# A change to a kernel

A Trainium2 kernel in raw Bass. Each change is traced through the code before it is run; then its result is given, and at the end why.

## The inputs

From the reference program:

~~~python
D_MODEL = 1024
BATCH = 1
SEQ = 256
DEPTH = 2
N_MIXERS = 2
N_A = (DEPTH + 1) // 2
N_B = DEPTH // 2
LRU_WIDTH = D_MODEL
N_LRU_BLOCKS = 4
LRU_BLOCK = LRU_WIDTH // N_LRU_BLOCKS
CONV_WIDTH = 4
LRU_C = 8.0
A_MIN = 0.9
A_MAX = 0.999
HEAD_DIM = 64
N_HEADS = D_MODEL // HEAD_DIM
Q_BLOCK = 128
D_FF = int(math.ceil(8 * D_MODEL / 3 / 256)) * 256
RMS_EPS = 1e-6
DEPTH_2 = 1
MOBA_HEADS = 8
MOBA_HEAD_DIM = 64
MOBA_BLOCK = 256
MOBA_TOPK = 3
MOBA_Q_CHUNK = 64
DIFF_HEADS = 4
DIFF_HEAD_DIM = 64
ATTN_Q_BLOCK = 128
ROPE_THETA = 10000.0
N_GROUPS = 4
EXPERTS_PER_GROUP = 8
N_EXPERTS = N_GROUPS * EXPERTS_PER_GROUP
EXPERT_TOPK = 2
D_EXPERT = 512
NORM_EPS = 1e-6
NEG_INF = -1e30
MOBA_WIDTH = MOBA_HEADS * MOBA_HEAD_DIM
DIFF_QK_WIDTH = DIFF_HEADS * 2 * DIFF_HEAD_DIM
DIFF_V_WIDTH = DIFF_HEADS * 2 * DIFF_HEAD_DIM
_SEGMENTS = (MOBA_WIDTH, MOBA_WIDTH, MOBA_WIDTH, DIFF_QK_WIDTH, DIFF_QK_WIDTH, DIFF_V_WIDTH, D_MODEL, D_MODEL)
IN_WIDTH = sum(_SEGMENTS)
def setup_inputs(seed=0):
    out = dict(first_inputs(seed))
    for name, value in second_inputs(seed + 1).items():
        if name != "x":
            out[name + "_2"] = value
    return out
def setup_inputs(seed=0):
    import zlib
    import numpy as np
    out = dict(_drawn_inputs(seed))
    spreads = {}
    factors = {'lru_gate_b': 8.0,
     'b_ada_2': 3.224,
     'norm1_g_2': 8.0,
     'lambda_q1_2': 8.0,
     'lambda_k1_2': 8.0,
     'lambda_k2_2': 8.0,
     'diff_subln_g_2': 8.0,
     'norm2_g_2': 5.242,
     'b_group_2': 7.684,
     'b_expert_2': 8.0,
     'final_g_2': 2.949}
    for name, (base, spread) in spreads.items():
        noise = np.random.default_rng([zlib.crc32(name.encode()), seed]).standard_normal(out[name].shape)
        drawn = base * np.exp(spread * noise) if base else spread * noise
        out[name] = jnp.asarray(drawn.astype(out[name].dtype))
    for name, factor in factors.items():
        out[name] = (out[name] * factor).astype(out[name].dtype)
    return out
~~~

## The kernel

This version passes the check below. Parts that the changes do not touch are left out, as marked.

~~~python
from contextlib import ExitStack
import numpy as np
import concourse.bass as bass
from concourse import mybir
F32 = mybir.dt.float32
F32R = mybir.dt.float32r
BF16 = mybir.dt.bfloat16
I32 = mybir.dt.int32
ALU = mybir.AluOpType
ACT = mybir.ActivationFunctionType
AX_X = mybir.AxisListType.X
P = 128
SEQ = 256
D = 1024
KC = D // P
TC = SEQ // P
# ... lines 17 to 20 left out
HD = 64
N_EXP, N_GRP, GRP = 32, 4, 8
D_EXP = 512
EC = D_EXP // P
SLOTS = 2 * SEQ
SC = SLOTS // P
WIN = 64
SLOT_PAD = SLOTS + WIN
EPS = 1e-6
SCALE = HD ** -0.5
NEG = -1e30
LAM_INIT = 0.2
HALF = KC // 2
C_ID, C_AFTER, C_BEFORE, C_ONES, C_ROT, C_STICK, C_NEG = 0, 128, 256, 384, 512, 640, 1024
# ... lines 35 to 40 stand in the diff
         + ["q0", "q1", "k0", "k1", "v0", "v1", "wo0", "wo1"] + [f"ffn1_{i}" for i in range(FFN_STEPS)]
         + ["qm", "km", "vm", "qd", "kd", "vd", "gm0", "gm1", "gd0", "gd1", "pm", "pd", "out0", "out1"])
RING = [n for n in UNITS if not n.startswith("ffn")]
PLACES = 3
UNIT = 4096
FFN_UNIT = 6144
MATRIX = 4096
# ... lines 48 to 50 left out
EXP_LN_TABLE = 6
# ... lines 52 to 63 left out
             "gm0": "gm1", "gm1": "gm3", "gd0": "gd1", "gd1": "gd3", "pm": "ym3", "pd": "yd3"}
def summed_by(name):
    return SUMMED.index(name) + 1
# ... lines 67 to 73 stand in the diff
        def sem(name):
            return ctx.enter_context(nc.semaphore(name))
        with nc.sbuf_tensor("parts", [P, 3 * MATRIX], F32R) as parts:
            pass
# ... lines 78 to 80 left out
        xT = sb("xT", [P, KC, SEQ])
        with nc.sbuf_tensor("big_parts", [P, 2048 + 9728], F32R) as big_parts:
            pass
        with nc.sbuf_tensor("big_half", [P, 2 * (2048 + 9728)], BF16) as big_half:
            pass
# ... lines 86 to 97 stand in the diff
        before = cst[:, C_BEFORE:C_BEFORE + P]
        ones = cst[:, C_ONES:C_ONES + P]
        rot = cst[:, C_ROT:C_ROT + P]
        not_before = cst[:, C_STICK:C_STICK + P]
        minus_ones = cst[:, C_STICK + P:C_STICK + 2 * P]
        negm = cst[:, C_NEG:C_NEG + 384]
        iota8 = cst[:, C_IOTA:C_IOTA + GRP]
        row_no = cst[:, C_ROW:C_ROW + 1]
        def flat(lo, n):
            return big[:, lo:lo + n]
        def fm(lo, k=KC):
            return flat(lo, k * SEQ).rearrange("p (k t) -> p k t", k=k)
        hT = fm(0)
        WORK = 2048
# ... lines 112 to 134 left out
        TMP = WORK + 8192
        rope = flat(TMP, 512)
        rope_t = flat(TMP + 512, 512)
        rope_u = flat(TMP + 1024, 512)
        ada_place = [wbuf[:, at:at + UNIT].rearrange("p (j f) -> p j f", j=ADA_GROUP) for at in (2 * MATRIX, 3 * MATRIX + FFN_UNIT)]
        c_row = wbuf[:, 6 * MATRIX - D:6 * MATRIX]
# ... lines 141 to 147 stand in the diff
        spread = flat(10752, 1024).rearrange("p (j t) -> p j t", j=2)
        slot_bc, weight_bc = flat(9728, 512), flat(10240, 512)
        diag_g = flat(10752, KC * P).rearrange("p (k j) -> p k j", k=KC)
        xw = [flat(2048 + i * KC * WIN, KC * WIN).rearrange("p (k s) -> p k s", k=KC) for i in range(EXPERT_SLOTS)]
        xw_more = flat(3584, KC * WIN).rearrange("p (k s) -> p k s", k=KC)
        silE, hidE = flat(4096, 256), flat(4352, 256)
        hidT = flat(4608, 2 * P).rearrange("p (j s) -> p j s", j=2)
        yE = [flat(512 * q, 512) for q in range(2)]
        comb = [flat(1024 + 256 * q, SEQ) for q in range(2)]
# ... lines 157 to 163 stand in the diff
        a_loaded = [sem(f"a_loaded{i}") for i in range(3)]
        fi_loaded = [sem(f"fi_loaded{i}") for i in range(2)]
        fo_loaded = [sem(f"fo_loaded{i}") for i in range(2)]
        unit_summed = sem("unit_summed")
        ada_loaded = [sem(f"ada_loaded{i}") for i in range(2)]
        ada_used = sem("ada_used")
        gates_in = sem("gates_in")
        const_in, cols_in, x_in, rope_in, route_in = (sem(n) for n in ("const_in", "cols_in", "x_in", "rope_in", "route_in"))
        slotno_in = sem("slotno_in")
        lam_in = sem("lam_in")
        tile_done = sem("tile_done")
        evac = [sem(f"evac{b}") for b in range(4)]
        ones_ready, c_in, silu_c = sem("ones_ready"), sem("c_in"), sem("silu_c")
        x_ready = sem("x_ready")
        sq_done, sum_done, ms_done, root_done = (sem(n) for n in ("sq_done", "sum_done", "ms_done", "root_done"))
        h_part, h_ready = sem("h_part"), sem("h_ready")
        dve_ch, act_ch = sem("dve_ch"), sem("act_ch")
        sp8_ready = sem("sp8_ready")
        conv_done, tanh_done, tanh_kept, mult_done, gelu_done, y_done = (
            sem(n) for n in ("conv_done", "tanh_done", "tanh_kept", "mult_done", "gelu_done", "y_done"))
        ffn_g, ffn_gu, ffn_silu, ffn_hid, ffn_hid_hi, ffn_hid_lo = (
            sem(n) for n in ("ffn_g", "ffn_gu", "ffn_silu", "ffn_hid", "ffn_hid_hi", "ffn_hid_lo"))
        fh_hi, fh_lo, fg_hi, fg_lo, fu_hi, fu_lo, fd_hi, fd_lo = (
            sem(n) for n in ("fh_hi", "fh_lo", "fg_hi", "fg_lo", "fu_hi", "fu_lo", "fd_hi", "fd_lo"))
        mask_ready_half = sem("mask_ready_half")
        z_done, soft_done, sp_done, suf_done, w_done, o_done, o_evac = (
            sem(n) for n in ("z_done", "soft_done", "sp_done", "suf_done", "w_done", "o_done", "o_evac"))
        mod_ready = sem("mod_ready")
        roped = sem("roped")
        s_done, s_max, p_exp, p_norm, t_done, pt_evac, av_done, av_evac = (
            sem(n) for n in ("s_done", "s_max", "p_exp", "p_norm", "t_done", "pt_evac", "av_done", "av_evac"))
# ... lines 195 to 200 stand in the diff
            sem(n) for n in ("htok_pe", "htok_ev", "pick_ready", "spread_ready", "gather_pe", "gather_ev", "spread_pe", "spread_ev"))
        info_ready = sem("info_ready")
        gu_loaded = [sem(f"gu_loaded{i}") for i in range(EXPERT_SLOTS)]
        d_loaded = [sem(f"d_loaded{i}") for i in range(EXPERT_SLOTS)]
        def steps(name):
            return [sem(f"{name}_first"), sem(f"{name}_more")]
# ... lines 207 to 213 stand in the diff
        def unit_view(name):
            at = RING.index(name) % PLACES * UNIT
            v = ring_a[:, at:at + UNIT]
# ... lines 217 to 278 left out
        def window(start, w):
            at = nc.s_assert_within(start + w * WIN, 0, SLOTS, skip_runtime_bounds_check_because="w * WIN is less than the expert's slots, which end by SLOTS, or w is 0")
# ... lines 281 to 293 left out
        def _(sp):
            sp.dma_start(xT[:], a["x"].rearrange("p (k t) -> p k t", k=KC)).then_inc(x_in, 16)
            def load_unit(name):
# ... lines 297 to 300 left out
                dst = unit_view(name)
# ... lines 302 to 370 left out
            sp.wait_ge(stored, 16 * TC)
        @block.gpsimd
        def _(pool):
            wait_used(pool, f"ffn0_{FFN_STEPS - 1}")
            pool.dma_start(c_row, a["c_2"].to_broadcast([P, D])).then_inc(c_in, 16)
            for u in range(ADA_UNITS):
# ... lines 377 to 387 stand in the diff
                n_more, before_more = more_windows(pool, e)
                with pool.If(n_more > 0), pool.Fori(0, n_more) as w:
                    nc.gpsimd.tensor_copy(xw_more, xs[:, :, window(start, w + 1)]).then_inc(xw_ready[1], 1)
                    pool.wait_ge(more_done, before_more + w + 1)
                pool.wait_ge(gu_done[0], e + 1)
                nc.gpsimd.tensor_copy(xw[s], xs[:, :, window(start, 0)]).then_inc(xw_ready[0], 1)
# ... lines 394 to 398 left out
            pool.wait_ge(spread_ev, 2)
            for k in range(KC):
                ins = nc.gpsimd.tensor_scalar(diag_g[:, k], ident, col(R_FIN + k, 1), None, ALU.mult)
            ins.then_inc(diag_ready, 1)
        @block.scalar
        def _(act):
            n_chain = [0]
            def link(ins):
                n_chain[0] += 1
                ins.then_inc(act_ch, 1)
                act.wait_ge(act_ch, n_chain[0])
            def norm_square(n):
                for b in range(4):
                    if n:
                        act.wait_ge(x_ready, 4 * (n - 1) + b + 1)
                    elif b == 0:
                        act.wait_ge(x_in, 16)
                    nc.scalar.activation((hT if n else square_0)[:, 2 * b:2 * b + 2], xT[:, 2 * b:2 * b + 2], ACT.Square).then_inc(sq_done, 1)
            def norm_root(n):
                act.wait_ge(ms_done, n + 1)
                nc.scalar.activation(rstd[:], rstd[:], ACT.Sqrt).then_inc(root_done, 1)
            def norm_shift(n, shift):
                for k in range(KC):
                    act.wait_ge(h_part, KC * (n - 3) + k + 1)
                    nc.scalar.activation(hT[:, k], hT[:, k], ACT.Identity, bias=ada[:, shift + k:shift + k + 1]).then_inc(h_ready, 1)
# ... lines 424 to 453 left out
            for n in range(4):
                for g in range(2):
                    name = f"gate{n}_{g}"
                    wait_tile(act, name)
                    for d in range(2):
                        m = 2 * n + d
                        dst = (rg, ib)[g][:, m]
# ... lines 461 to 467 left out
                hf = n // 2
# ... lines 469 to 560 left out
            act.wait_ge(mod_ready, 4)
            nc.scalar.activation(small[:, 300:302], small[:, 298:300], ACT.Exp).then_inc(mod_ready, 1)
            def expo(s):
# ... lines 564 to 566 left out
                nc.scalar.activation(p[:, 128:384], p[:, 128:384], ACT.Exp, bias=small[:, m + 1:m + 2],
                                     accum_out=small[:, t + 1:t + 2]).then_inc(p_exp, 1)
            def pt_copy(u):
# ... lines 570 to 572 left out
                nc.scalar.activation(ptb[u % 2], ps[:, 6, 0:384], ACT.Copy).then_inc(pt_evac, 1)
            def av_copy(u):
                act.wait_ge(av_done, u + 1)
                dst = qm[:, u // 2] if u < 8 else qd[:, u - 8]
                nc.scalar.activation(dst, ps[:, 7, 0:256], ACT.Copy).then_inc(av_evac, 1)
            def gate(name, dst):
                wait_tile(act, name)
                nc.scalar.activation(dst, bank(name), ACT.Sigmoid).then_inc(evac_sem(name), 1)
# ... lines 581 to 592 left out
                if u >= 8 or u % 2 == 1:
                    av_copy(u)
            act.wait_ge(av_evac, 8)
# ... lines 596 to 604 stand in the diff
                                           bias=small[:, 96 + c:97 + c], accum_out=small[:, 110 + c:111 + c])
# ... lines 606 to 621 stand in the diff
                nc.scalar.activation(silE, ps[:, 0, 0:256], ACT.Silu).then_inc(silu_done[q], 1)
                act.wait_ge(down_done[q], count + 1)
                nc.scalar.activation(yE[q], ps[:, 2, :], ACT.Copy).then_inc(y_ev[q], 1)
            nc.scalar.activation(small[:, 388:389], ones[:, 0:1], ACT.Silu)
            nc.scalar.nop().then_inc(y_ev[0], 1)
# ... lines 627 to 637 left out
            for c in range(TC):
                act.wait_ge(fin_pe, 2 * c + 1)
                nc.scalar.activation(otok[:, c, 0:512], ps[:, 2 * c, :], ACT.Identity, scale=small[:, 392 + c:393 + c]).then_inc(fin_ev[c], 1)
        @block.vector
        def _(dve):
            n_chain = [0]
            def link(ins):
                n_chain[0] += 1
                ins.then_inc(dve_ch, 1)
                dve.wait_ge(dve_ch, n_chain[0])
            def norm_scale(n, gains, done=h_part, after=lambda k: None):
                dst = xT if done is x_ready else hT
                dve.wait_ge(sum_done, n + 1)
                nc.vector.tensor_scalar(rstd[:], ps[:, SUM_BANK[n], 0:SEQ], 1.0 / D, EPS, ALU.mult, ALU.add).then_inc(ms_done, 1)
                dve.wait_ge(root_done, n + 1)
                link(nc.vector.reciprocal(rstd[:], rstd[:]))
                for k in range(KC):
                    ins = nc.vector.scalar_tensor_tensor(out=dst[:, k], in0=xT[:, k], scalar=gains(k), in1=rstd[:], op0=ALU.mult, op1=ALU.mult)
                    if done is not x_ready or k % 2 == 1:
                        ins.then_inc(done, 1)
                    after(k)
# ... lines 659 to 680 left out
            def subtract(lo, whole, hi, hi_sem, count, done):
# ... lines 682 to 793 left out
            def ada_product(u, j):
                w, at = ada_place[u % 2][:, j], ADA_GROUP * u + j
# ... lines 796 to 899 left out
            link(nc.vector.tensor_scalar(flat(0, 1024), ps[:, 4:6, :].rearrange("p b n -> p (b n)"), 1.0 / P, EPS, ALU.mult, ALU.add))
            nc.vector.nop().then_inc(oms_done, 1)
            dve.wait_ge(oroot_done, 1)
            link(nc.vector.reciprocal(flat(0, 1024), flat(0, 1024)))
# ... lines 904 to 914 stand in the diff
                wait_evac(dve, f"ym{i}")
                g2 = gd[:, 2 * i:2 * i + 2]
                nc.vector.tensor_tensor(g2, bank(f"yd{i}").rearrange("p (k t) -> p k t", k=2), g2, ALU.mult).then_inc(evac_sem(f"yd{i}"), 1)
                wait_evac(dve, f"yd{i}")
                nc.vector.tensor_tensor(gm[:, 2 * i:2 * i + 2], gm[:, 2 * i:2 * i + 2], g2, ALU.add).then_inc(merged_ready, 1)
            def gated_residual(at, bank0):
                for k in range(KC):
                    ins = nc.vector.scalar_tensor_tensor(out=xT[:, k], in0=ps[:, bank0 + k // 2, (k % 2) * 256:(k % 2 + 1) * 256],
                                                         scalar=ada[:, at + k:at + k + 1], in1=xT[:, k], op0=ALU.mult, op1=ALU.add)
                    if k % 2 == 1:
# ... lines 925 to 995 stand in the diff
            link(V.tensor_tensor_scan(sm(128, 32), cst[:, C_ONES:C_ONES + 32], sm(96, 32), 0.0, ALU.mult, ALU.add))
            link(V.tensor_tensor(sm(128, 32), sm(128, 32), sm(96, 32), ALU.subtract))
# ... lines 998 to 1014 stand in the diff
                dve.wait_ge(silu_done[q], count + 1)
                V.tensor_tensor(hidE, silE, ps[:, 0, 256:512], ALU.mult).then_inc(hid_done[q], 1)
                dve.wait_ge(hidT_pe[q], count + 1)
# ... lines 1018 to 1021 left out
                ins.then_inc(comb_ready[q], 1)
                dve.wait_ge(comb_ready[q], 2 * count + (1 if q else 2))
                V.tensor_tensor(comb[q], comb[q], comb_t[q], ALU.add).then_inc(comb_ready[q], 1)
# ... lines 1025 to 1033 left out
            V.tensor_scalar(small[:, 390:392], ps[:, 0, 0:TC], 1.0 / D, EPS, ALU.mult, ALU.add).then_inc(fin_ms, 1)
# ... lines 1035 to 1041 left out
        def _(pe):
            mm = nc.tensor.matmul
            def norm_sums(n):
                for k in range(KC):
                    if k % 2 == 0:
                        pe.wait_ge(sq_done, 4 * n + k // 2 + 1)
                    ins = mm(ps[:, SUM_BANK[n], 0:SEQ], ones, (hT if n else square_0)[:, k], start=(k == 0), stop=(k == KC - 1))
                ins.then_inc(sum_done, 1)
# ... lines 1050 to 1054 left out
            def wait_rows(i, k):
                pe.wait_ge(h_ready, KC * i + k + 1)
# ... lines 1057 to 1157 left out
            def scores(c):
# ... lines 1159 to 1164 left out
                for lo, hi, ks, q0 in ((0, 256, 0, 0), (256, 384, P, P)):
                    for h in range(2):
                        rows = slice(h * HD, (h + 1) * HD)
# ... lines 1168 to 1219 left out
            def softmax_scores(s):
                q, k = (qm, km) if s < 8 else (qd, kd)
                c, lo = (s % 8) // 2, (s % 2) * HD
# ... lines 1223 to 1246 left out
            for u in range(12):
# ... lines 1248 to 1273 left out
                mm(b[:, 128:256], v1, pt[:, 256:384], start=False, stop=True, skip_group_check=True).then_inc(av_done, 1)
            pe.wait_ge(osq_done, 1)
            for i in range(4):
                ins = mm(ps[:, 4 + i // 2, (i % 2) * 256:(i % 2 + 1) * 256], ones, fm(0, 4)[:, i], start=True, stop=True)
            ins.then_inc(osum_done, 1)
# ... lines 1279 to 1284 stand in the diff
                product_pair(f"yd{i}", unit_view("pd"), 2 * i, 4, qd)
            for u in range(2):
                wait_unit(pe, f"out{u}")
# ... lines 1288 to 1324 stand in the diff
                for j in range(HALF):
                    for h in range(2):
                        at = HALF * h + j
                        ins = mm(ps[:, 4 + at // 2, (at % 2) * SEQ:(at % 2 + 1) * SEQ], yE[q][h * WIN:(h + 1) * WIN, j * P:(j + 1) * P], comb[q][h * WIN:(h + 1) * WIN, :],
                                 start=(start and at % 2 == 0), stop=stop, skip_group_check=True)
                return ins
            def pe_window(q, count, s, loads, between):
# ... lines 1332 to 1334 left out
                for k in range(KC):
                    for h in range(2):
                        at = ps[h * WIN:(h + 1) * WIN, 0, :].rearrange("p (m f) -> p m f", m=2)
# ... lines 1338 to 1351 left out
            def expert(e, s, loads):
                def combine_previous():
                    pe.wait_ge(y_ev[0], e + 1)
                    pe.wait_ge(comb_ready[0], 2 * e + 1)
                    combine(0)
                n_more, before_more = more_windows(pe, e)
                with pe.If(n_more > 0), pe.Fori(0, n_more) as w:
                    pe.wait_ge(y_ev[0], e + 1)
                    pe_window(1, before_more + w, s, loads, lambda: None)
                    pe.wait_ge(y_ev[1], before_more + w + 1)
                    pe.wait_ge(comb_ready[1], 2 * (before_more + w) + 2)
# ... lines 1363 to 1370 stand in the diff
            for e in range(N_EXP - N_EXP % EXPERT_SLOTS, N_EXP):
                expert(e, e % EXPERT_SLOTS, e // EXPERT_SLOTS + 1)
            pe.wait_ge(y_ev[0], N_EXP + 1)
            pe.wait_ge(comb_ready[0], 2 * N_EXP + 1)
# ... lines 1375 to 1381 stand in the diff
            pe.wait_ge(diag_ready, 1)
            pe.wait_ge(fin_ms, 1)
            for c in range(TC):
# ... lines 1385 to 1413 left out
_INS = ["x", "mix_norm", "ffn_norm", "final_norm", "lru_w_in", "lru_b_in", "lru_conv_w", "lru_conv_b", "lru_gate_w", "lru_gate_b",
# ... lines 1415 to 1418 left out
_ROWS_A = ["mix_norm", "ffn_norm", "lru_b_in", "lru_conv_w", "lru_conv_b", "lru_gate_b", "lru_lambda", "lru_b_out", "final_norm"]
_ROWS_B = ["norm1_g_2", "norm2_g_2", "final_g_2", "b_ada_2", "diff_subln_g_2"]
_ROUTE = ["w_group_2", "w_expert_2"]
_ROW_VALUES = ["b_group_2", "b_expert_2", "lambda_q1_2", "lambda_k1_2", "lambda_q2_2", "lambda_k2_2"]
def kernel(**inputs):
# ... lines 1424 to 1426 left out
    arrays, aps = {}, {}
    given = {name: np.ascontiguousarray(inputs[name]) for name in _INS if name not in _ROWS_A + _ROWS_B + _ROUTE + _ROW_VALUES}
    given["columns"] = np.ascontiguousarray(np.concatenate([np.asarray(inputs[name]).reshape(-1, P) for name in _ROWS_A + _ROWS_B]).T)
    given["x"] = np.ascontiguousarray(np.asarray(inputs["x"])[0].T.reshape(KC, P, SEQ).transpose(1, 0, 2).reshape(P, KC * SEQ))
# ... lines 1431 to 1443 stand in the diff
~~~

## The check

Each version is built for the chip and then run in the instruction-level simulator with its race detector on. The run must end, and the outputs must be finite and agree with the reference within bounds. A version can fail by a data race, a semaphore race, a deadlock, NaN or inf, wrong values, a read of memory that it has not written, or a refusal by the build. The simulator fills memory that was never written with NaN and refuses most reads of bytes that still belong to an earlier tile. The race detector takes semaphore waits and drains, with what follows from them, as order. Queue order serves between TensorE's matmuls and transposes, except in the row-tile case below; on another engine it does not order a compute instruction's write after an earlier compute instruction's read, whatever the distance. It also counts as data races, when nothing orders them, two engines on one PSUM bank and 32-partition quadrant, reads included; two matmuls from different row tiles of one tiling mode into one bank and quadrant; and two Pool instructions in which different Q7 cores both read or both write the same 16 partitions, the cores being counted from each operand's start partition. A wait on an engine's compute instruction covers its earlier compute instructions. Most reads of SBUF or PSUM bytes last written under another tensor's name are refused, padding included.

## Change 1, to the kernel above

~~~diff
--- before.py
+++ after.py
@@ -35,6 +35,7 @@
 C_IOTA = 1408
 C_ROW = C_IOTA + GRP
 N_CONST = C_ROW + 1
+N_ROUTE = N_GRP + N_EXP
 R_MIX, R_FFN, R_BIN, R_CW, R_CB, R_GB, R_LAM, R_BOUT, R_FIN1, N_ROWS_A = 0, 16, 32, 48, 80, 88, 104, 112, 120, 128
 R_N1, R_N2, R_FIN, R_ADA, R_SUB, N_ROWS_B = 0, 8, 16, 24, 72, 73
 UNITS = (["rec0", "rec1", "gates", "gb0", "gb1", "lo0", "lo1"] + [f"ffn0_{i}" for i in range(FFN_STEPS)]
@@ -67,7 +68,7 @@
 ADA_UNITS = 12
 ADA_GROUP = 4
 ADA_EARLY = 10
-def program(nc, a, out):
+def program(nc, a, mod_dram, out):
     with ExitStack() as ctx:
         def sb(name, shape, dt=F32):
             return ctx.enter_context(nc.sbuf_tensor(name, shape, dt))
@@ -86,12 +87,17 @@
         big = sb("big", [P, 2048 + 9728])
         cst = sb("cst", [P, N_CONST])
         cols = sb("cols", [P, N_ROWS_A + N_ROWS_B])
+        with nc.sbuf_tensor("rstd_half", [P, 2 * SEQ], BF16) as count_half:
+            pass
         rstd = sb("rstd", [P, SEQ])
         ada = sb("ada", [P, 48])
         gain = sb("gain", [P, 2, KC])
         small = sb("small", [P, 400])
         bias36 = sb("bias36", [P, N_GRP + N_EXP])
         info = sb("info", [1, 3 * N_EXP], I32)
+        turned_mod = cols[:, R_CW:R_CW + 2 * KC]
+        both_parts = small[:, 324:324 + N_ROUTE]
+        before_half, ones_half, mask_half = count_half[:, 0:P], count_half[:, P:2 * P], count_half[:, 2 * P:2 * P + 2 * N_EXP]
         ps = ctx.enter_context(nc.psum_tensor("ps", [P, 8, 512], F32))
         ident = cst[:, C_ID:C_ID + P]
         after = cst[:, C_AFTER:C_AFTER + P]
@@ -141,7 +147,10 @@
         pbuf = [flat(TMP + 384 * i, 384) for i in range(2)]
         ptb = [flat(TMP + 768 + 384 * i, 384) for i in range(2)]
         h2tok = flat(2048, 2048).rearrange("p (c f) -> p c f", c=TC)
-        pick = flat(4096, 1024).rearrange("p (c s) -> p c s", c=TC)
+        h2_part = [big_parts[:, lo:lo + 2048].rearrange("p (c f) -> p c f", c=TC) for lo in (0, 2048)]
+        pick = big_parts[:, 4096:5120].rearrange("p (c s) -> p c s", c=TC)
+        part_logits = flat(9728, SEQ)
+        zero_half = big_half[:, 2 * 10752:2 * 10752 + 512]
         slot_no = flat(5120, SLOTS)
         pick_t = flat(5632, SLOTS)
         xs = flat(5120, KC * SLOT_PAD).rearrange("p (k s) -> p k s", k=KC)
@@ -157,7 +166,7 @@
         comb_t = [flat(1536 + 256 * q, SEQ) for q in range(2)]
         row_slot, row_slot_t = flat(4864, SEQ // WIN * N_EXP), flat(1536, SEQ // WIN * N_EXP)
         otok = flat(2048, 2048).rearrange("p (c f) -> p c f", c=TC)
-        w_route = flat(WORK + 9728 - KC * 36, KC * 36).rearrange("p (k n) -> p k n", k=KC)
+        w_route, route_t = (flat(TMP + 512 * i, KC * WIN).rearrange("p (k n) -> p k n", k=KC) for i in range(2))
         def col(row, table=0):
             i = row + (N_ROWS_A if table else 0)
             return cols[:, i:i + 1]
@@ -195,6 +204,9 @@
         osq_done, osum_done, oms_done, oroot_done, on_ready = (
             sem(n) for n in ("osq_done", "osum_done", "oms_done", "oroot_done", "on_ready"))
         merged_ready = sem("merged_ready")
+        mod_stored, mod_turned, route_sum, route_shift = (sem(n) for n in ("mod_stored", "mod_turned", "route_sum", "route_shift"))
+        part_done, part_ev, row_sq, half_ms, row_rstd, logit_read, zero_ready, h2_hi, h2_lo = (
+            sem(n) for n in ("part_done", "part_ev", "row_sq", "half_ms", "row_rstd", "logit_read", "zero_ready", "h2_hi", "h2_lo"))
         logit_done, gexp_done, gmax_done, e2_done, m2_ready, mask_ready, pos_done = (
             sem(n) for n in ("logit_done", "gexp_done", "gmax_done", "e2_done", "m2_ready", "mask_ready", "pos_done"))
         htok_pe, htok_ev, pick_ready, spread_ready, gather_pe, gather_ev, spread_pe, spread_ev = (
@@ -207,7 +219,7 @@
         xw_ready, gu_done, silu_done, hid_done, hidT_pe, hidT_ev, down_done, y_ev, comb_ready = (
             steps(n) for n in ("xw_ready", "gu_done", "silu_done", "hid_done", "hidT_pe", "hidT_ev", "down_done", "y_ev", "comb_ready"))
         more_done = sem("more_done")
-        first_zero, diag_ready = sem("first_zero"), sem("diag_ready")
+        rows_end, diag_ready = sem("rows_end"), sem("diag_ready")
         y2_done, fin_sum, fin_ms, fin_root, fin_rstd, fin_pe, stored = (
             sem(n) for n in ("y2_done", "fin_sum", "fin_ms", "fin_root", "fin_rstd", "fin_pe", "stored"))
         fin_ev = [sem(f"fin_ev{c}") for c in range(TC)]
@@ -377,11 +389,21 @@
                 if u >= 2:
                     pool.wait_ge(ada_used, u - 1)
                 pool.dma_start(ada_place[u % 2], a["w_ada_2"][:, ADA_GROUP * u:ADA_GROUP * (u + 1), :]).then_inc(ada_loaded[u % 2], 16)
+            pool.wait_ge(mod_ready, 2)
+            for v, at in enumerate((gain[:, 1], ada[:, 24:32])):
+                pool.dma_start(mod_dram[v].rearrange("(k p) -> p k", p=P), at, allow_slow_non_contiguous=True).then_inc(mod_stored, 16)
+            pool.wait_ge(mod_stored, 32)
+            pool.dma_start(turned_mod.rearrange("p (v k) -> p v k", v=2), mod_dram.rearrange("v (p k) -> p v k", k=KC)).then_inc(mod_turned, 16)
             pool.wait_ge(av_done, 12)
             pool.dma_start(w_route, a["w_route"].rearrange("p (k n) -> p k n", k=KC)).then_inc(route_in, 16)
             pool.wait_ge(x_ready, 4 * 6)
             pool.dma_start(slot_no, a["slot_numbers"]).then_inc(slotno_in, 16)
-            pool.wait_ge(gather_ev, KC + 1)
+            for i, q in enumerate((0, 2, 1, 3)):
+                at = (slice(None), q // 2, slice((q % 2) * 512, (q % 2 + 1) * 512))
+                pool.wait_ge(h2_hi, i + 1)
+                nc.gpsimd.tensor_tensor(h2_part[1][at], h2tok[at], h2_part[0][at].bitcast(F32), ALU.subtract).then_inc(h2_lo, 1)
+            pool.wait_ge(gather_ev, KC)
+            pool.wait_ge(rows_end, 1)
             pool.wait_ge(info_ready, 1)
             def expert(e, s):
                 start = start_of(pool, e)
@@ -596,9 +618,25 @@
             nc.scalar.activation(fm(0, 4), qd, ACT.Square).then_inc(osq_done, 1)
             act.wait_ge(oms_done, 1)
             nc.scalar.activation(fm(0, 4), fm(0, 4), ACT.Sqrt).then_inc(oroot_done, 1)
-            norm_square(6)
-            norm_root(6)
-            norm_shift(6, 24)
+            act.add_instruction(mybir.InstLoadActFuncSet(name=nc.get_next_instruction_name(), act_func_set_id=EXP_LN_TABLE, ins=[], outs=[]))
+            order = (0, 2, 1, 3)
+            for i, q in enumerate(order):
+                act.wait_ge(htok_pe, i + 1)
+                c, hf = q // 2, q % 2
+                nc.scalar.activation(h2tok[:, c, hf * 512:(hf + 1) * 512], ps[:, q, :], ACT.Square,
+                                     accum_out=small[:, 288 + q:289 + q]).then_inc(row_sq, 1)
+            act.wait_ge(half_ms, 1)
+            act.wait_ge(row_sq, 4)
+            for c in range(TC):
+                ins = nc.scalar.activation(small[:, 294 + c:295 + c], small[:, 289 + 2 * c:290 + 2 * c], ACT.Ln, scale=1.0 / D, bias=small[:, 292 + c:293 + c])
+            link(ins)
+            nc.scalar.activation(small[:, 294:296], small[:, 294:296], ACT.Exp, scale=-0.5).then_inc(row_rstd, 1)
+            act.wait_ge(row_rstd, 1)
+            for i, q in enumerate(order):
+                c, hf = q // 2, q % 2
+                at = (slice(None), c, slice(hf * 512, (hf + 1) * 512))
+                nc.scalar.activation(h2tok[at], ps[:, q, :], ACT.Identity, scale=small[:, 294 + c:295 + c])
+                nc.scalar.activation(h2_part[0][at], ps[:, q, :], ACT.Identity, scale=small[:, 294 + c:295 + c]).then_inc(h2_hi, 1)
             for c in range(TC):
                 act.wait_ge(gmax_done, 1)
                 ins = nc.scalar.activation(small[:, 100 + 4 * c:104 + 4 * c], small[:, 36 * c:36 * c + 4], ACT.Exp,
@@ -606,16 +644,15 @@
             ins.then_inc(gexp_done, 1)
             act.wait_ge(m2_ready, 1)
             nc.scalar.activation(small[:, 114:116], small[:, 112:114], ACT.Exp).then_inc(e2_done, 1)
-            for q in range(4):
-                act.wait_ge(htok_pe, q + 1)
-                nc.scalar.activation(h2tok[:, q // 2, (q % 2) * 512:(q % 2 + 1) * 512], ps[:, q, :], ACT.Copy).then_inc(htok_ev, 1)
+            act.wait_ge(mod_turned, 16)
             for k in range(KC):
                 act.wait_ge(gather_pe, k + 1)
-                nc.scalar.activation(xs[:, k, 0:SLOTS], ps[:, k % 4, :], ACT.Copy).then_inc(gather_ev, 1)
+                nc.scalar.activation(xs[:, k, 0:SLOTS], ps[:, k % 4, :], ACT.Identity, scale=turned_mod[:, k:k + 1],
+                                     bias=turned_mod[:, KC + k:KC + k + 1]).then_inc(gather_ev, 1)
             act.wait_ge(spread_pe, 1)
-            nc.scalar.activation(slot_bc, ps[:, 4, :], ACT.Identity, bias=1.0).then_inc(spread_ev, 1)
+            nc.scalar.activation(slot_bc, ps[:, 0, :], ACT.Identity, bias=1.0).then_inc(spread_ev, 1)
             act.wait_ge(spread_pe, 2)
-            nc.scalar.activation(weight_bc, ps[:, 5, :], ACT.Copy).then_inc(spread_ev, 1)
+            nc.scalar.activation(weight_bc, ps[:, 1, :], ACT.Copy).then_inc(spread_ev, 1)
             act.wait_ge(info_ready, 1)
             def act_window(q, count):
                 act.wait_ge(gu_done[q], count + (1 if q else 1 + EXPERT_SLOTS))
@@ -904,11 +941,18 @@
             link(nc.vector.tensor_scalar(small[:, 303:304], col(R_SUB, 1), 1.0 - LAM_INIT, None, ALU.mult))
             nc.vector.scalar_tensor_tensor(out=flat(WORK + 3072, 1024), in0=flat(WORK + 3072, 1024), scalar=small[:, 303:304], in1=flat(0, 1024),
                                            op0=ALU.mult, op1=ALU.mult).then_inc(on_ready, 1)
+            dve.wait_ge(route_in, 16)
+            shift_w = small[:, 160:160 + WIN]
+            link(nc.vector.tensor_tensor(route_t, w_route, ada[:, 24:32].unsqueeze(2).to_broadcast([P, KC, WIN]), ALU.mult))
+            nc.vector.reduce_sum(shift_w, route_t.rearrange("p k n -> p n k"), AX_X)
+            nc.vector.tensor_tensor(w_route, w_route, gain[:, 1].unsqueeze(2).to_broadcast([P, KC, WIN]), ALU.mult).then_inc(route_sum, 1)
             for i in range(4):
                 wait_tile(dve, f"ym{i}")
                 wait_evac(dve, f"gm{i}")
                 g2 = gm[:, 2 * i:2 * i + 2]
                 nc.vector.tensor_tensor(g2, bank(f"ym{i}").rearrange("p (k t) -> p k t", k=2), g2, ALU.mult).then_inc(evac_sem(f"ym{i}"), 1)
+            dve.wait_ge(route_shift, 1)
+            nc.vector.tensor_tensor(bias36[:], bias36[:], ps[:, 7, 0:N_ROUTE], ALU.add)
             for i in range(4):
                 wait_tile(dve, f"yd{i}")
                 wait_evac(dve, f"gd{i}")
@@ -925,71 +969,83 @@
                         ins.then_inc(x_ready, 1)
             wait_used(dve, "out1")
             gated_residual(16, 4)
-            norm_scale(6, lambda k: gain[:, 1, k:k + 1])
-            dve.wait_ge(logit_done, 1)
             def sm(lo, n=1):
                 return small[:, lo:lo + n]
-            def both(f):
-                for c in range(TC):
-                    ins = f(c)
-                link(ins)
+            def by_chunk(lo, n):
+                return sm(lo, TC * n).rearrange("p (c n) -> p c n", c=TC)
+            def over(lo, n):
+                return sm(lo, TC).unsqueeze(2).to_broadcast([P, TC, n])
             V = nc.vector
-            LG, OHG, EM, O1, O2 = 0, 80, 120, 160, 224
-            both(lambda c: V.tensor_tensor(sm(LG + 36 * c, 36), ps[:, 4, 36 * c:36 * c + 36], bias36[:], ALU.add))
-            both(lambda c: V.reduce_max(sm(94 + c), sm(LG + 36 * c, 4), AX_X))
+            LG, GMAX, OHG, EM, T1, T2, O1, O2 = 0, 94, 80, 120, 136, 152, 160, 224
+            for h in range(2):
+                rows = slice(h * WIN, (h + 1) * WIN)
+                V.tensor_copy(both_parts[rows], ident[rows, h * WIN:h * WIN + N_ROUTE])
+            V.tensor_copy(before_half, before)
+            V.tensor_copy(ones_half, ones)
+            V.memset(zero_half, 0.0).then_inc(zero_ready, 1)
+            dve.wait_ge(row_sq, 2)
+            V.tensor_scalar(sm(292, 2), sm(288, 4).rearrange("p (c h) -> p h c", c=TC)[:, 0], 1.0 / D, EPS, ALU.mult, ALU.add).then_inc(half_ms, 1)
+            dve.wait_ge(part_done, 1)
+            V.tensor_copy(part_logits, ps[:, 4, 0:SEQ]).then_inc(part_ev, 1)
+            dve.wait_ge(logit_done, 1)
+            dve.wait_ge(row_rstd, 1)
             for c in range(TC):
-                ins = V.tensor_scalar(sm(96 + c), sm(94 + c), -1.0, None, ALU.mult)
-            ins.then_inc(gmax_done, 1)
+                ins = V.scalar_tensor_tensor(out=sm(LG + N_ROUTE * c, N_ROUTE), in0=ps[:, 5, N_ROUTE * c:N_ROUTE * (c + 1)], scalar=sm(294 + c), in1=bias36[:],
+                                             op0=ALU.mult, op1=ALU.add)
+            ins.then_inc(logit_read, 1)
+            dve.wait_ge(logit_read, 1)
+            logits = by_chunk(LG, N_ROUTE)
+            link(V.reduce_max(sm(GMAX, 2), logits[:, :, 0:N_GRP], AX_X))
+            V.tensor_scalar(sm(96, 2), sm(GMAX, 2), -1.0, None, ALU.mult).then_inc(gmax_done, 1)
             def first_max(src, n, top, dst, tmp):
-                both(lambda c: V.tensor_scalar(sm(dst(c), n), sm(src(c), n), sm(top(c)), -64.0, ALU.is_equal, ALU.mult))
-                both(lambda c: V.tensor_tensor(sm(dst(c), n), sm(dst(c), n), iota8[:, 0:n], ALU.add))
-                both(lambda c: V.tensor_reduce(sm(tmp + c), sm(dst(c), n), AX_X, ALU.min))
-                both(lambda c: V.tensor_scalar(sm(dst(c), n), sm(dst(c), n), sm(tmp + c), None, ALU.is_equal))
-            first_max(lambda c: LG + 36 * c, 4, lambda c: 94 + c, lambda c: OHG + 4 * c, 116)
-            both(lambda c: V.tensor_scalar(sm(EM + 8 * c, 8), sm(LG + 36 * c + 4, 8), sm(OHG + 4 * c), None, ALU.mult))
-            for g in range(1, N_GRP):
-                both(lambda c: V.scalar_tensor_tensor(out=sm(EM + 8 * c, 8), in0=sm(LG + 36 * c + 4 + 8 * g, 8), scalar=sm(OHG + 4 * c + g),
-                                                      in1=sm(EM + 8 * c, 8), op0=ALU.mult, op1=ALU.add))
-            both(lambda c: V.reduce_max(sm(118 + c), sm(EM + 8 * c, 8), AX_X))
-            first_max(lambda c: EM + 8 * c, 8, lambda c: 118 + c, lambda c: 136 + 8 * c, 116)
-            both(lambda c: V.scalar_tensor_tensor(out=sm(EM + 8 * c, 8), in0=sm(136 + 8 * c, 8), scalar=-3e38, in1=sm(EM + 8 * c, 8),
-                                                  op0=ALU.mult, op1=ALU.add))
-            both(lambda c: V.reduce_max(sm(152 + c), sm(EM + 8 * c, 8), AX_X))
+                link(V.tensor_tensor(dst, src, over(top, n), ALU.is_equal))
+                link(V.scalar_tensor_tensor(out=dst, in0=dst, scalar=-64.0, in1=iota8[:, 0:n].unsqueeze(1).to_broadcast([P, TC, n]), op0=ALU.mult, op1=ALU.add))
+                link(V.tensor_reduce(sm(tmp, 2), dst, AX_X, ALU.min))
+                link(V.tensor_tensor(dst, dst, over(tmp, n), ALU.is_equal))
+            group = by_chunk(OHG, N_GRP)
+            first_max(logits[:, :, 0:N_GRP], N_GRP, GMAX, group, 116)
+            group_of = group.unsqueeze(3).to_broadcast([P, TC, N_GRP, GRP])
+            def spread_out(lo):
+                return sm(lo, TC * N_EXP).rearrange("p (c g e) -> p c g e", c=TC, g=N_GRP)
+            link(V.tensor_tensor(spread_out(O1), logits[:, :, N_GRP:].rearrange("p c (g e) -> p c g e", g=N_GRP), group_of, ALU.mult))
+            own = by_chunk(EM, GRP)
+            link(V.reduce_sum(own, spread_out(O1).rearrange("p c g e -> p c e g"), AX_X))
+            link(V.reduce_max(sm(118, 2), own, AX_X))
+            first = by_chunk(T1, GRP)
+            first_max(own, GRP, 118, first, 116)
+            link(V.scalar_tensor_tensor(out=own, in0=first, scalar=-3e38, in1=own, op0=ALU.mult, op1=ALU.add))
+            link(V.reduce_max(sm(T2, 2), own, AX_X))
+            V.tensor_tensor(sm(112, 2), sm(T2, 2), sm(118, 2), ALU.subtract).then_inc(m2_ready, 1)
+            first_max(own, GRP, T2, own, 116)
+            for lo, chosen in ((O1, first), (O2, own)):
+                ins = V.tensor_tensor(spread_out(lo), chosen.unsqueeze(2).to_broadcast([P, TC, N_GRP, GRP]), group_of, ALU.mult)
+            link(ins)
+            V.tensor_tensor(mask_half, sm(O1, 64), sm(O2, 64), ALU.add).then_inc(mask_ready, 1)
+            dve.wait_ge(gexp_done, 1)
+            dve.wait_ge(pos_done, 1)
+            START = 0
+            link(V.tensor_tensor_scan(sm(32, 32), cst[:, C_ONES:C_ONES + 32], ps[:, 0, 64:96], 0.0, ALU.mult, ALU.add))
+            link(V.tensor_tensor(sm(START, 32), sm(32, 32), ps[:, 0, 64:96], ALU.subtract))
+            places = by_chunk(320, N_EXP)
+            link(V.tensor_tensor(places, ps[:, 0, 0:64].rearrange("p (c n) -> p c n", c=TC), sm(START, 32).unsqueeze(1).to_broadcast([P, TC, N_EXP]), ALU.add))
+            chosen = sm(O1, 128).rearrange("p (o n) -> p o n", o=2)
+            link(V.tensor_tensor(chosen, chosen, sm(320, 64).unsqueeze(1).to_broadcast([P, 2, 64]), ALU.mult))
+            link(V.reduce_sum(sm(384, 4), sm(O1, 128).rearrange("p (o n) -> p o n", o=4), AX_X))
+            dve.wait_ge(slotno_in, 16)
             for c in range(TC):
-                ins = V.tensor_tensor(sm(112 + c), sm(152 + c), sm(118 + c), ALU.subtract)
-            ins.then_inc(m2_ready, 1)
-            first_max(lambda c: EM + 8 * c, 8, lambda c: 152 + c, lambda c: EM + 8 * c, 116)
+                link(V.tensor_scalar(pick_t, slot_no, sm(384 + c), None, ALU.is_equal))
+                V.scalar_tensor_tensor(out=pick[:, c], in0=slot_no, scalar=sm(386 + c), in1=pick_t, op0=ALU.is_equal, op1=ALU.add).then_inc(pick_ready, 1)
+                dve.wait_ge(pick_ready, c + 1)
             dve.wait_ge(e2_done, 1)
-            dve.wait_ge(gexp_done, 1)
             link(V.tensor_scalar(sm(154, 2), sm(114, 2), 1.0, None, ALU.add))
             link(V.tensor_tensor(sm(154, 2), sm(154, 2), sm(110, 2), ALU.mult))
             link(V.reciprocal(sm(154, 2), sm(154, 2)))
             link(V.tensor_tensor(sm(156, 2), sm(154, 2), sm(114, 2), ALU.mult))
-            for g in range(N_GRP):
-                for c in range(TC):
-                    V.tensor_scalar(sm(O1 + 32 * c + 8 * g, 8), sm(136 + 8 * c, 8), sm(OHG + 4 * c + g), None, ALU.mult)
-                    ins = V.tensor_scalar(sm(O2 + 32 * c + 8 * g, 8), sm(EM + 8 * c, 8), sm(OHG + 4 * c + g), None, ALU.mult)
-            link(ins)
-            V.tensor_tensor(sm(320, 64), sm(O1, 64), sm(O2, 64), ALU.add).then_inc(mask_ready, 1)
-            dve.wait_ge(pos_done, 1)
-            START = 0
-            link(V.tensor_copy(sm(32, 32), ps[:, 5, 64:96]))
-            link(V.tensor_tensor_scan(sm(START, 32), cst[:, C_ONES:C_ONES + 32], sm(32, 32), 0.0, ALU.mult, ALU.add))
-            link(V.tensor_tensor(sm(START, 32), sm(START, 32), sm(32, 32), ALU.subtract))
-            both(lambda c: V.tensor_tensor(sm(320 + 32 * c, 32), ps[:, 5, 32 * c:32 * c + 32], sm(START, 32), ALU.add))
-            link(V.tensor_tensor(sm(O1, 64), sm(O1, 64), sm(320, 64), ALU.mult))
-            link(V.tensor_tensor(sm(O2, 64), sm(O2, 64), sm(320, 64), ALU.mult))
-            both(lambda c: V.reduce_sum(sm(384 + c), sm(O1 + 32 * c, 32), AX_X))
-            both(lambda c: V.reduce_sum(sm(386 + c), sm(O2 + 32 * c, 32), AX_X))
-            dve.wait_ge(slotno_in, 16)
-            for c in range(TC):
-                link(V.tensor_scalar(pick_t, slot_no, sm(384 + c), None, ALU.is_equal))
-                link(V.scalar_tensor_tensor(out=pick[:, c], in0=slot_no, scalar=sm(386 + c), in1=pick_t, op0=ALU.is_equal, op1=ALU.add))
-            V.nop().then_inc(pick_ready, 1)
             for i, lo in enumerate((384, 386, 154, 156)):
                 for c in range(TC):
                     ins = V.tensor_scalar(spread[:, i // 2, (i % 2) * SEQ + c * P:(i % 2) * SEQ + (c + 1) * P], ident, sm(lo + c), None, ALU.mult)
             ins.then_inc(spread_ready, 1)
+            link(V.tensor_tensor(sm(32, 32), sm(32, 32), sm(START, 32), ALU.subtract))
             link(V.tensor_scalar(sm(96, 32), sm(32, 32), float(WIN), None, ALU.is_gt))
             for w in range(2, SEQ // WIN):
                 link(V.scalar_tensor_tensor(out=sm(96, 32), in0=sm(32, 32), scalar=float(w * WIN), in1=sm(96, 32), op0=ALU.is_gt, op1=ALU.add))
@@ -998,17 +1054,15 @@
             V.tensor_copy(info[:, 0:32], small[0:1, 0:32])
             V.tensor_copy(info[:, 32:64], small[0:1, 96:128])
             V.tensor_copy(info[:, 64:96], small[0:1, 128:160]).then_inc(info_ready, 1)
+            dve.wait_ge(gather_pe, KC)
+            V.memset(xs[:, :, SLOTS:], 0.0).then_inc(rows_end, 1)
             for w in range(SEQ // WIN):
                 V.tensor_scalar(row_slot_t[:, w * N_EXP:(w + 1) * N_EXP], sm(START, 32), row_no, float(w * WIN + 1), ALU.add, ALU.add)
                 ins = V.tensor_scalar(sm(160 + w * N_EXP, 32), sm(32, 32), float(-w * WIN), row_no, ALU.add, ALU.is_gt)
             link(ins)
+            link(V.tensor_tensor(row_slot, row_slot_t, sm(160, 128), ALU.mult))
             V.memset(yE[0], 0.0)
-            V.memset(comb[0], 0.0).then_inc(first_zero, 1)
-            V.nop().then_inc(comb_ready[0], 1)
-            dve.wait_ge(gather_pe, KC)
-            V.tensor_tensor(row_slot, row_slot_t, sm(160, 128), ALU.mult)
-            link(V.memset(xs[:, :, SLOTS:], 0.0))
-            V.nop().then_inc(gather_ev, 1)
+            V.memset(comb[0], 0.0).then_inc(comb_ready[0], 1)
             dve.wait_ge(info_ready, 1)
             dve.wait_ge(spread_ev, 2)
             def dve_window(q, count, at):
@@ -1279,6 +1333,8 @@
             wait_unit(pe, "pm")
             for i in range(4):
                 product_pair(f"ym{i}", unit_view("pm"), 2 * i, 4, qm)
+            pe.wait_ge(route_sum, 1)
+            mm(ps[:, 7, 0:N_ROUTE], ones, small[:, 160:160 + N_ROUTE], start=True, stop=True).then_inc(route_shift, 1)
             pe.wait_ge(on_ready, 1)
             wait_unit(pe, "pd")
             for i in range(4):
@@ -1288,37 +1344,53 @@
                 pe.wait_ge(merged_ready, 2 * u + 2)
                 ins = accumulate(unit_view(f"out{u}"), 4, 4 * u, lambda k: gm[:, k], u == 0, u == 1)
                 ins.then_inc(unit_summed, 1)
-            norm_sums(6)
-            pe.wait_ge(route_in, 16)
+            for b in range(4):
+                pe.wait_ge(x_ready, 4 * 5 + b + 1)
+                for h in range(2):
+                    ins = mm(ps[h * WIN:(h + 1) * WIN, 4, 0:SEQ], w_route[:, 2 * b + h], xT[:, 2 * b + h], start=(b == 0), stop=(b == 3))
+                if b == 3:
+                    ins.then_inc(part_done, 1)
+                for c in range(TC):
+                    for k in range(2 * b, 2 * b + 2):
+                        ins = nc.tensor.transpose(ps[:, 2 * c + k // 4, (k % 4) * P:(k % 4 + 1) * P], xT[:, k, c * P:(c + 1) * P], ident)
+                    if b % 2 == 1:
+                        ins.then_inc(htok_pe, 1)
+            pe.wait_ge(part_ev, 1)
             for c in range(TC):
-                for k in range(KC):
-                    wait_rows(5, k)
-                    ins = mm(ps[:, 4, 36 * c:36 * c + 36], hT[:, k, c * P:(c + 1) * P], w_route[:, k], start=(k == 0), stop=(k == KC - 1))
+                ins = mm(ps[:, 5, N_ROUTE * c:N_ROUTE * (c + 1)], part_logits[:, c * P:(c + 1) * P], both_parts, start=True, stop=True)
             ins.then_inc(logit_done, 1)
-            for q in range(4):
-                for j in range(4):
-                    ins = nc.tensor.transpose(ps[:, q, j * P:(j + 1) * P], hT[:, 4 * (q % 2) + j, (q // 2) * P:(q // 2 + 1) * P], ident)
-                ins.then_inc(htok_pe, 1)
+            pe.wait_ge(logit_read, 1)
+            pe.wait_ge(zero_ready, 1)
+            for b in range(4, 8):
+                mm(ps[:, b, :], zero_half[:, 0:P], zero_half, start=True, stop=False, skip_group_check=True)
+            pe.wait_ge(h2_hi, 4)
             pe.wait_ge(mask_ready, 1)
-            m0, m1 = small[:, 320:352], small[:, 352:384]
-            mm(ps[:, 5, 0:32], before, m0, start=True, stop=True)
-            mm(ps[:, 5, 32:64], ones, m0, start=True, stop=False)
-            mm(ps[:, 5, 32:64], before, m1, start=False, stop=True)
-            mm(ps[:, 5, 64:96], ones, m0, start=True, stop=False)
-            mm(ps[:, 5, 64:96], ones, m1, start=False, stop=True).then_inc(pos_done, 1)
-            pe.wait_ge(htok_ev, 4)
+            at, m0, m1 = ps[:, 0, :], mask_half[:, 0:N_EXP], mask_half[:, N_EXP:]
+            mm(at[:, 0:64], before_half, mask_half, start=True, stop=False, skip_group_check=True)
+            mm(at[:, 32:64], ones_half, m0, start=False, stop=True, skip_group_check=True)
+            mm(at[:, 64:96], ones_half, m0, start=False, stop=False, skip_group_check=True)
+            mm(at[:, 64:96], ones_half, m1, start=False, stop=True, skip_group_check=True).then_inc(pos_done, 1)
+            def gather(k, c):
+                for i, part in enumerate(h2_part):
+                    turned = part[:, c].rearrange("t (p k) -> t k p", k=KC)[:, k]
+                    ins = mm(ps[:, k % 4, :], turned, pick[:, c], start=(c == 0 and i == 0), stop=(c == TC - 1 and i == 1))
+                return ins
+            pe.wait_ge(h2_lo, 4)
             pe.wait_ge(pick_ready, 1)
-            for k in range(KC):
-                if k >= 4:
-                    pe.wait_ge(gather_ev, k - 3)
-                for c in range(TC):
-                    turned = h2tok[:, c].rearrange("t (p k) -> t k p", k=KC)[:, k]
-                    ins = mm(ps[:, k % 4, :], turned, pick[:, c], start=(c == 0), stop=(c == TC - 1))
-                ins.then_inc(gather_pe, 1)
+            for k in range(4):
+                gather(k, 0)
+            pe.wait_ge(pick_ready, 2)
+            for k in range(4):
+                gather(k, 1).then_inc(gather_pe, 1)
+            for k in range(4, KC):
+                pe.wait_ge(gather_ev, k - 3)
+                gather(k, 0)
+                gather(k, 1).then_inc(gather_pe, 1)
             pe.wait_ge(spread_ready, 1)
             for q in range(2):
-                mm(ps[:, 4 + q, :], ones, spread[:, q], start=True, stop=True).then_inc(spread_pe, 1)
-            pe.wait_ge(gather_ev, KC + 1)
+                pe.wait_ge(gather_ev, 5 + q)
+                mm(ps[:, q, :], ones, spread[:, q], start=True, stop=True).then_inc(spread_pe, 1)
+            pe.wait_ge(gather_ev, KC)
             pe.wait_ge(spread_ev, 2)
             pe.wait_ge(info_ready, 1)
             def combine(q, start=False, stop=False):
@@ -1363,8 +1435,6 @@
                     combine(1).then_inc(more_done, 1)
                 pe_window(0, e, s, loads, combine_previous)
             nc.tensor.nop().then_inc(gu_done[0], EXPERT_SLOTS)
-            pe.wait_ge(first_zero, 1)
-            combine(0, start=True)
             with pe.Fori(0, N_EXP // EXPERT_SLOTS) as j:
                 for s in range(EXPERT_SLOTS):
                     expert(EXPERT_SLOTS * j + s, s, j + 1)
@@ -1375,7 +1445,7 @@
             combine(0, stop=True).then_inc(y2_done, 1)
             for k in range(KC):
                 if k % 2 == 0:
-                    pe.wait_ge(sq_done, 4 * 7 + k // 2 + 1)
+                    pe.wait_ge(sq_done, 4 * 6 + k // 2 + 1)
                 for c in range(TC):
                     ins = mm(ps[:, 0, c:c + 1], hT[:, k, c * P:(c + 1) * P], ones[:, 0:1], start=(k == 0 and c == 0), stop=(k == KC - 1), skip_group_check=True)
             ins.then_inc(fin_sum, 1)
@@ -1431,13 +1501,15 @@
     given["w_down_2"] = np.ascontiguousarray(np.asarray(inputs["w_down_2"]).reshape(1, N_EXP, EC, P, D).transpose(0, 1, 3, 2, 4))
     given["rows"] = np.ascontiguousarray(np.concatenate([np.asarray(inputs[name]).reshape(1, -1) for name in _ROW_VALUES], axis=1))
     given["w_route"] = np.ascontiguousarray(np.concatenate([np.asarray(inputs[name])[0] for name in _ROUTE], axis=1)
-                                            .reshape(KC, P, -1).transpose(1, 0, 2).reshape(P, -1))
+                                            .reshape(KC, P, N_ROUTE).transpose(1, 0, 2))
+    given["w_route"] = np.pad(given["w_route"], ((0, 0), (0, 0), (0, WIN - N_ROUTE))).reshape(P, KC * WIN)
     given["w_ada_2"] = np.ascontiguousarray(np.asarray(inputs["w_ada_2"])[0].T.reshape(6 * KC, P, D).transpose(1, 0, 2))
     given["c_2"] = np.ascontiguousarray(np.asarray(inputs["c_2"]).reshape(1, D))
     for name, array in {**given, **constant_arrays()}.items():
         arrays[f"in_{name}"] = array
         aps[name] = nc.dram_tensor(f"in_{name}", array.shape, mybir.dt.from_np(array.dtype), kind="ExternalInput").ap()
     out = nc.dram_tensor("out", (1, SEQ, D), F32, kind="ExternalOutput").ap()
-    program(nc, aps, out)
+    mod_dram = nc.dram_tensor("mod_dram", (2, D), F32).ap()
+    program(nc, aps, mod_dram, out)
     result = _run(nc, [arrays], core_ids=[0])
     return result.results[0]["out"]
~~~

### Trace

1. The diff in order:
 - `N_ROUTE` = 36. `program` takes `mod_dram`.
 - `rstd_half` (512 BF16) lies under `rstd`. New views: `turned_mod` = cols 48..63, `both_parts` = small 324..359.
 - `h2_part` 0..2047 and 2048..4095, `pick` 4096..5119, `part_logits` 9728..9983, `zero_half` at floats 10752..11007, `w_route` 10240..10751, `route_t` 10752..11263.
 - New semaphores; `rows_end` replaces `first_zero`.
 - Pool: a round trip of gain and shift through DRAM, the low parts, new waits.
 - ACT: norm 6 is replaced by row squares, Ln/Exp and hi parts; gather evacuation gains scale and bias; spread reads banks 0 and 1.
 - DVE: routing shift, batched router, padding memset.
 - PE: shift product in bank 7, part logits in bank 4, transposes in 0..3, logits in 5, zeroing of 4..7, counts in 0, split gathers, `sq_done` 4 * 6.
 - Host: `w_route` padded to 64.

2. Aliases. `rstd_half` is 512 × 2 = 1024 bytes, and `rstd` is 256 × 4 = 1024, allocated right after the release. `before_half`, `ones_half` and `mask_half` end at column 320. All are written and read under `rstd_half`. The last `rstd` readers are DVE instructions of earlier norms, with many semaphore waits since. Closed.

3. Modulation through DRAM. Both stores give 16, and `pool.wait_ge(mod_stored, 32)` precedes the load. Element k*128+p is stored from [p, k]; the load puts feature p*8+k at `turned_mod[p, v*8+k]`. The gather's `"t (p k) -> t k p"` gives the same feature on partition p. Do cols 48..63 still have readers? They are layer 0 convolution weights, and Pool has passed `wait_used(pool, f"ffn0_...")` and `mod_ready`. The lines that raise `mod_ready` to 2 are left out; `ADA_EARLY` = 10 units cover columns 0..39, which hold the shift 24..31 and, as far as printed lines suggest, the scale. Nothing printed contradicts it.

4. Routing shift. `w_route` arrives after `av_done` 12, so the softmax buffers under 10240..11263 are finished. DVE waits `route_in`, links `route_t`, sums over k into small 160..223, then scales `w_route` and raises `route_sum`. Could PE and DVE block each other? DVE raises `route_sum` before it needs ym0; PE issues ym0..3, then the shift product, then yd; DVE reads bank 7 after `route_shift`, before any `merged_ready`. Output products into banks 4..7 wait for `merged_ready`. ACT's last bank 7 read precedes `osq_done`. No cycle or collision.

5. Part logits. At b=0 PE waits `x_ready` 21, raised after k=1, so DVE has finished bank 4. h=0 writes partitions 0..63 and h=1 64..127, each with its own start; the Trainium skill's PSUM page clears bits per bank and written quadrants, so the two groups do not disturb each other. K is 128 in both, hence no row-tile conflict. The last at b=3 raises `part_done`. DVE writes `both_parts` before `part_ev`; row 64h+n selects column n, so the second product adds both halves. DVE multiplies by rstd and adds bias plus shift, which equals the former normalised logits.

6. Transposes. At b=1 banks 0 and 2 are complete, at b=3 banks 1 and 3, matching order (0, 2, 1, 3). Sums go to small 288, 290, 289, 291. `row_sq` 2 gives DVE 288 and 290, the two columns its rearrange selects. Does ACT's concurrent write of 289 touch them? No, different bytes. Ln takes 289+2c with bias 292+c, the full mean plus EPS; Exp with -0.5 is the reciprocal root. `link` and `row_rstd` order the chain on ACT.

7. Hi and lo parts. The Square output in `h2tok` is followed by `act.wait_ge(row_sq, 4)` before the rewrite. Pool waits `h2_hi` i+1, covering both ACT writes of that quarter, reads `h2tok` as `big` and `h2_part[0]` as `big_parts`, and writes the same elements of `h2_part[1]`. It reads SBUF only. PE waits `h2_lo` 4 and reads both under `big_parts`, in one dtype with `pick`.

8. Router. Four-dimensional views are [P, 2, 4, 8], three free dimensions. O1 is scratch, linked before it becomes a mask. Ties still take the first index: minimum of index - 64. The logits at 0..71 are overwritten only after `gexp_done`. sm(32, 32) holds inclusive ends, then ends minus START gives counts again before `is_gt`. Sums at 384..387 are O1c0, O1c1, O2c0, O2c1, as before. The scan reads one PSUM operand.

9. Counts in bank 0. PE waits `h2_hi` 4, so ACT has left the bank. First matmul: start, columns 0..63. Columns 32..63 then add; 64..95 meet clear bits and overwrite, then add m1. Per the skill's PSUM page a matmul without `first_mm` does exactly that. DVE's reads of bank 0 are linked ahead of `pick_ready` 1, and gather(0, 0) waits for it.

10. Gathers. k=0..3 keep one open group in each of four banks. `gather_pe` 1 follows `pick_ready` 2, so `slot_no` and `pick_t` are no longer read when ACT writes xs. k=4 waits `gather_ev` 1, k=7 waits 4. Spread q=0 waits 5 (k=4 left bank 0), q=1 waits 6. Expert work waits `spread_ev` 2.

11. Removed zero combine. Banks 4..7 get zeros with start after `part_ev` and `logit_read`; 6 and 7 were released by `x_ready` 24. `zero_half` is overwritten by `spread` only after `pos_done`, later on PE. Later combines have start False and add onto set bits. `comb_ready[0]` still begins at 1, now on the memset after yE[0]'s. Both memsets, `row_slot` and the padding follow `gather_pe` 8; Pool waits `rows_end`.

12. Counts elsewhere. Norms 0..5 give 24 `sq_done`, so the final sum starts at 25. `x_ready` is unchanged at 24. The w_route padding matches 8 × 64.

13. Weighed: no fault follows from the printed lines. The riskiest new access is the in-place low part over `h2tok`, closed by `pool.wait_ge(h2_hi, i + 1)` and PE's `h2_lo` 4; next is the bank 0 reuse, closed by `pick_ready`. A residue of doubt remains over the unseen `mod_ready` increments. The forecast is a pass.

Verdict before the run: it passes the check (chance of passing: 80 in 100).

### Result

The version passed the check. It also gave the right result on a Trainium2 chip.

## Why change 1 passed

A near version failed with a data race:

~~~text
RaceCondition: Single-core race (core 0)
WRITE(small) without proper synchronization with prior op READ(small) which is Activation instruction #333, but this WRITE is only synchronized with Activation instructions through #332.
Prior Instruction I-1371 : ACT Activation wait:S[gather_pe]>=5 out=[dt.float32@big_set+7424:[[11776, 128], [1, 512]]] in=[dt.float32@ps_set:[[4096, 128], [1, 512]], dt.float32@small_set+268:[[400, 128], [1, 1]], dt.float32@small_set+260:[[400, 128], [1, 1]], 0] func=ActivationFunctionType.Identity  update:S[gather_ev]++1
[cut]
~~~

From that version to this one:

~~~diff
--- before.py
+++ after.py
@@ -96,5 +96,5 @@
         bias36 = sb("bias36", [P, N_GRP + N_EXP])
         info = sb("info", [1, 3 * N_EXP], I32)
-        turned_mod = small[:, 256:272]
+        turned_mod = cols[:, R_CW:R_CW + 2 * KC]
         both_parts = small[:, 324:324 + N_ROUTE]
         before_half, ones_half, mask_half = count_half[:, 0:P], count_half[:, P:2 * P], count_half[:, 2 * P:2 * P + 2 * N_EXP]
~~~

The risky place is where the turned scale and shift live while ACT evacuates the gathers. ACT reads them until k = 7 with `scale=turned_mod[:, k:k + 1]` and `bias=turned_mod[:, KC + k:KC + k + 1]`. DVE meanwhile goes on after `dve.wait_ge(gather_pe, KC)` and writes `sm(160 + w * N_EXP, 32)`, small columns 160..287 over four trips.

`gather_pe` 8 proves little about ACT: before k = 7 PE waited only `gather_ev` 4, so ACT is known to be done through k = 3. The near version had `turned_mod = small[:, 256:272]`. Its message names the ACT read with `wait:S[gather_pe]>=5`, which is k = 4, at columns 268 and 260, and says the write is ordered only through #332. The writer is not named; likely it is the w = 3 write, columns 256..287. The O2 write (224..287) also covers those columns before the gathers, so the values themselves would be lost too (not run separately).

This version's `turned_mod = cols[:, R_CW:R_CW + 2 * KC]` puts the data in `cols` 48..63, outside every `small` write. The earlier contents are layer 0 convolution weights, and Pool passed `wait_used(pool, f"ffn0_{FFN_STEPS - 1}")` before it overwrote them. The deciding rule, from the message, is that a write needs a wait covering another engine's last read of the same bytes.

The trace in hindsight. Step 3 came nearest: it placed `turned_mod` in `cols` 48..63 and asked about earlier readers. It did not ask who writes while ACT still reads in the gathers, which is what the near version got wrong; step 13 ranked other accesses as riskier. Step 10 had the needed count, k = 7 waits `gather_ev` 4, but used it for PSUM banks only. Step 3 rested on left-out lines for `mod_ready` and the convolution readers; the pass shows no race there in the simulator, and the chip run gave the right result.

To carry over. When a change parks data in a shared scratch tensor until a late reader, list every later write to those columns and count how far the writer's wait reaches into that reader: here `gather_pe` 8 covered ACT only through k = 3.
